# A change to a kernel

A Trainium2 kernel in raw Bass. Each change is traced through the code before it is run; then its result is given, and at the end why.

## The inputs

From the reference program:

~~~python
D_MODEL = 2048
BATCH = 1
SEQ = 256
DEPTH = 1
Q_BLOCK = 128
SWA_HEADS = 8
SWA_KV_HEADS = 2
SWA_HEAD_DIM = 64
SWA_WINDOW = 128
SB_HEADS = 4
SB_HEAD_DIM = 128
NSA_HEADS = 8
NSA_KV_HEADS = 2
NSA_HEAD_DIM = 64
CMP_BLOCK = 32
CMP_STRIDE = 16
CMP_HIDDEN = 256
SEL_BLOCK = 64
SEL_TOPK = 8
NSA_WINDOW = 512
D_FF = -(-8 * D_MODEL // (3 * 256)) * 256
NEG = -1e30
SEL_FORCE = 1e9
RMS_EPS = 1e-6
IN_SPLITS = (
    SWA_HEADS * SWA_HEAD_DIM, SWA_KV_HEADS * SWA_HEAD_DIM, SWA_KV_HEADS * SWA_HEAD_DIM,
    SB_HEADS * SB_HEAD_DIM, SB_HEADS * SB_HEAD_DIM, SB_HEADS * SB_HEAD_DIM,
    NSA_HEADS * NSA_HEAD_DIM,
    NSA_KV_HEADS * NSA_HEAD_DIM, NSA_KV_HEADS * NSA_HEAD_DIM,
    NSA_KV_HEADS * NSA_HEAD_DIM, NSA_KV_HEADS * NSA_HEAD_DIM,
    NSA_KV_HEADS * NSA_HEAD_DIM, NSA_KV_HEADS * NSA_HEAD_DIM,
    3 * NSA_HEADS,
    3 * D_MODEL,
)
N_IN = sum(IN_SPLITS)
kernel_name = "hybrid_swa_stickbreak_nsa_block"
_drawn_inputs = setup_inputs
def setup_inputs(seed: int = 0) -> dict:
    key = jax.random.key(seed)
    ks = jax.random.split(key, 20)
    f32 = jnp.float32
    def nrm(k, shape, fan_in):
        return jax.random.normal(k, shape, f32) * (fan_in ** -0.5)
    def gain(k, shape):
        return 1.0 + 0.02 * jax.random.normal(k, shape, f32)
    cmp_in = CMP_BLOCK * NSA_HEAD_DIM
    w_a = SWA_HEADS * SWA_HEAD_DIM
    w_b = SB_HEADS * SB_HEAD_DIM
    w_c = NSA_HEADS * NSA_HEAD_DIM
    return {
        "x": jax.random.normal(ks[0], (BATCH, SEQ, D_MODEL), f32),
        "norm_mix": gain(ks[1], (DEPTH, D_MODEL)),
        "w_in": nrm(ks[2], (DEPTH, D_MODEL, N_IN), D_MODEL),
        "swa_sinks": 0.5 * jax.random.normal(ks[3], (DEPTH, SWA_HEADS), f32),
        "cmp_pe_k": 0.1 * jax.random.normal(ks[4], (DEPTH, CMP_BLOCK, NSA_HEAD_DIM), f32),
        "cmp_w1_k": nrm(ks[5], (DEPTH, cmp_in, CMP_HIDDEN), cmp_in),
        "cmp_w2_k": nrm(ks[6], (DEPTH, CMP_HIDDEN, NSA_HEAD_DIM), CMP_HIDDEN),
        "cmp_pe_v": 0.1 * jax.random.normal(ks[7], (DEPTH, CMP_BLOCK, NSA_HEAD_DIM), f32),
        "cmp_w1_v": nrm(ks[8], (DEPTH, cmp_in, CMP_HIDDEN), cmp_in),
        "cmp_w2_v": nrm(ks[9], (DEPTH, CMP_HIDDEN, NSA_HEAD_DIM), CMP_HIDDEN),
        "w_branch_swa": nrm(ks[10], (DEPTH, w_a, D_MODEL), w_a),
        "w_branch_sb": nrm(ks[11], (DEPTH, w_b, D_MODEL), w_b),
        "w_branch_nsa": nrm(ks[12], (DEPTH, w_c, D_MODEL), w_c),
        "w_out": nrm(ks[13], (DEPTH, D_MODEL, D_MODEL), D_MODEL),
        "norm_ffn": gain(ks[14], (DEPTH, D_MODEL)),
        "w_gate": nrm(ks[15], (DEPTH, D_MODEL, D_FF), D_MODEL),
        "w_up": nrm(ks[16], (DEPTH, D_MODEL, D_FF), D_MODEL),
        "w_down": nrm(ks[17], (DEPTH, D_FF, D_MODEL), D_FF),
        "norm_final": gain(ks[18], (D_MODEL,)),
    }
def setup_inputs(seed=0):
    import zlib
    import numpy as np
    out = dict(_drawn_inputs(seed))
    spreads = {}
    factors = {'norm_mix': 4.566,
     'swa_sinks': 21.219,
     'cmp_pe_k': 8.0,
     'cmp_pe_v': 2.958,
     'norm_ffn': 4.038,
     'norm_final': 8.078}
    for name, (base, spread) in spreads.items():
        noise = np.random.default_rng([zlib.crc32(name.encode()), seed]).standard_normal(out[name].shape)
        drawn = base * np.exp(spread * noise) if base else spread * noise
        out[name] = jnp.asarray(drawn.astype(out[name].dtype))
    for name, factor in factors.items():
        out[name] = (out[name] * factor).astype(out[name].dtype)
    return out
~~~

## The kernel

This version passes the check below. Parts that the changes do not touch are left out, as marked.

~~~python
from contextlib import ExitStack
import concourse.bass as bass
from concourse import mybir
F32 = mybir.dt.float32
F32R = mybir.dt.float32r
ALU = mybir.AluOpType
ACT = mybir.ActivationFunctionType
AX_X = mybir.AxisListType.X
P = 128
TT = 2
S = TT * P
D = 2048
KD = D // P
W = 512
NC_D = D // W
FF = 5632
KF = FF // P
NC_F = FF // W
HD = 64
HEADS = 8
PAIRS = HEADS // 2
SB_HEADS = 4
N_CMP = 15
NP_CMP = 16
MLP_W = 256
EPS = 1e-6
NEG = -1.0e35
SCALE = 0.125
SB_SCALE = float(128) ** -0.5
QA, KA, VA = 0, 512, 640
QB, KB, VB = 768, 1280, 1792
QC, KCMP, VCMP, KSEL, VSEL, KWIN, VWIN = 2304, 2816, 2944, 3072, 3200, 3328, 3456
GC, NGC = 3584, 24
GATES = 3608
N_PROJ = GATES
WQ = 480
UK = 2
RING = 4
UPC = KD // UK
N_QKV = -(-N_PROJ // WQ)
U_MIX = N_QKV * UPC
U_OUT = U_MIX + 12 * UPC + 12 * 2
U_FFN = U_OUT + NC_D * UPC
LAG = 3
Q4 = W // 2
HALVES = ((0, 6), (6, NC_F))
KH = 4 * max(b - a for a, b in HALVES)
SEVEN = (0, 1, 2, 4, 5, 7)
DOWN_SEVEN = ((1, 4, 6, 9), (1, 4, 7))
DOWN_COLS = ((1, 2, 3), (1, 2))
SIG = 6
LINE = 512
MOVING, STATIONARY = 128, 192
X_PIECES = [(0, W // 2), (W // 2, W)] + [(_c * W, (_c + 1) * W) for _c in range(1, NC_D)]
GATE_COL = [GATES + 2 * D, GATES, GATES + D]
def mix_plan():
    plan, u = [], U_MIX
    for g in range(12):
        plan.append(("gate", g, u))
        u += UPC
        if g >= 5:
            plan.append(("branch", g - 5, u))
            u += 2
    for b in range(7, 12):
        plan.append(("branch", b, u))
        u += 2
    assert u == U_OUT
    return plan
MIX = mix_plan()
CHUNKS = [("qkv", c, c * UPC, UPC) for c in range(N_QKV)]
CHUNKS += [(k, i, u, {"gate": UPC, "branch": 2}[k]) for k, i, u in MIX]
CHUNKS += [("out", c, U_OUT + c * UPC, UPC) for c in range(NC_D)]
Q_FFN = len(CHUNKS)
def ffn_plan():
    plan = []
    for h, (a, b) in enumerate(HALVES):
        for i in range(a, b):
            g, up = ([(what, i, j) for j in range(UPC)] for what in ("gate", "up"))
            plan += g[0:5] if i == a else [last[4], g[0], g[1], g[2], last[5], last[6], last[7], g[3], g[4]]
            plan += [up[0], g[5], g[6], up[1], g[7], up[2], up[3]]
            last = up
        d = [[("down", (h, c), j) for j in range(2 * (b - a))] for c in range(NC_D)]
        plan += [d[0][0], last[4], d[0][1], last[5], d[0][2], last[6], last[7]] + d[0][3:] + d[1] + d[2] + d[3]
    return plan
FFN = ffn_plan()
U_END = U_FFN + len(FFN)
AT = {entry: U_FFN + n for n, entry in enumerate(FFN)}
GATE_END = {AT["gate", i, UPC - 1]: i for i in range(NC_F)}
GATE_END_0 = AT["gate", 0, UPC - 1]
UP_END = {AT["up", i, UPC - 1]: i for i in range(NC_F)}
ACT_T_AT = {AT[("down", (h, 0), 5) if i == b - 1 else ("gate", i + 1, 5)]: i
            for h, (a, b) in enumerate(HALVES) for i in range(a, b)}
ACT_LO_AT = {v if i + 1 in (b for _, b in HALVES) else v + LAG: i for v, i in ACT_T_AT.items()}
KD_H = [2 * (b - a) for a, b in HALVES]
DOWN_END = {AT["down", (h, c), KD_H[h] - 1]: (h, c) for h in range(2) for c in range(NC_D)}
LAST_DOWN = (1, NC_D - 1)
LAST_BANK = 6
def by_sevens(h, c):
    return c in DOWN_COLS[h]
def folded(h, c):
    return sum((g, b) <= (h, c) for g in range(2) for b in DOWN_COLS[g])
def is_seven(u):
    if not U_FFN <= u < U_END:
        return False
    what, i, j = FFN[u - U_FFN]
    if what == "down":
        return by_sevens(*i) and j in DOWN_SEVEN[i[0]]
    return what == "up" and j in SEVEN
SEVENS = [u for u in range(U_FFN, U_END) if is_seven(u)]
N_SEVEN = {u: n for n, u in enumerate(SEVENS)}
DOWN_MID = {AT["down", (h, c), DOWN_SEVEN[h][-1]]: (h, c) for h in range(2) for c in DOWN_COLS[h]}
ACT_SUM_AT = {AT["down", (h, 0), 3 + 2 * n]: (h, n) for h in range(2) for n in range(len(DOWN_SEVEN[h]))}
def act_sums(h, n):
    return h * len(DOWN_SEVEN[0]) + n
def half_of(i):
    return next(h for h, (a, b) in enumerate(HALVES) if a <= i < b)
CHUNK_OF = {}
for _q, (_k, _i, _u, _n) in enumerate(CHUNKS):
    for _j in range(_n):
        CHUNK_OF[_u + _j] = (_q, _j)
MLP_AT = [4, 6]
MLP_PIECE = 4
N_PIECE = KD // MLP_PIECE
BRANCH_END = {i: u + 1 for k, i, u in MIX if k == "branch"}
CMP = 8
N_SOFT = 13
def soft(i):
    if i < CMP:
        return ("sel", "win")[i % 2], i // 2
    return ("cmp", None) if i == CMP else ("swa", i - CMP - 1)
def soft_slot(i):
    return 9 + 3 * i if i <= CMP else 12 + 3 * i
SOFT_AT = {soft_slot(i): i for i in range(N_SOFT)}
PROBS_T_AT = {soft_slot(i) + 5: i for i in range(N_SOFT)}
VALUES_AT = {soft_slot(i) + 6: i for i in range(N_SOFT)}
PREP = [(0, "c", KCMP, 0), (1, "c", VCMP, 1), (2, "q", QC, 0), (3, "q", QC, 1), (4, "k", KSEL, 0), (5, "k", KWIN, 1),
        (34, "q", QA, 0), (35, "q", QA, 1), (36, "k", KA, 0),
        (50, "sq", QB, 0), (51, "sq", QB, 1), (52, "sk", KB, 0), (53, "sk", KB, 1)]
PREP_AT = {p[0]: n for n, p in enumerate(PREP)}
NSA_GATES_SLOT = 3
DVE_OUT = [(NC_D - 1, 0), (0, NC_D - 1)]
ACT_OUT = [(1, 2), (1, 2)]
def stick_slot(h, step):
    return 76 + 6 * h + step
STICK = {}
for _h in range(SB_HEADS):
    for _s in (0, 5, 9):
        STICK.setdefault(stick_slot(_h, _s), []).append((_h, _s))
def merge_T_at(m):
    return BRANCH_END[2 * NC_D + m] + LAG
def out_T_at(m):
    return U_OUT + (m + 1) * UPC - 1 + LAG
def evac_engine(q):
    return "act" if CHUNKS[q][0] == "gate" else "dve"
def evac_count(q):
    return sum(evac_engine(r) == evac_engine(q) for r in range(q + 1))
def width(u):
    return min(WQ, N_PROJ - u // UPC * WQ) if u < U_MIX else W
def landed(u):
    units = range(u % RING, u + 1, RING)
    twice = [v for v in units if v in CHUNK_OF and CHUNKS[CHUNK_OF[v][0]][0] == "branch"
             and CHUNKS[CHUNK_OF[v][0]][1] < 2 * NC_D]
    return 16 * (len(units) + len(twice))
def slope(h):
    return 2.0 ** -(h + 1)
def head(pr, a):
    return pr + PAIRS * a
def build_layer(nc, x_in, norm_mix, w_in, sinks, pe_k, w1_k, w2_k, pe_v, w1_v, w2_v,
                w_br_a, w_br_b, w_br_c, w_out, norm_ffn, w_gate, w_up, w_down, norm_final, out):
    ctx = ExitStack()
    with ctx:
        top = [nc.sbuf_base + (MOVING - nc.sbuf_base) % LINE]
        def at(name, shape, offset, dt=F32):
            return nc.alloc_sbuf_tensor_at(name, [P] + shape, dt, offset=offset)
        def place(name, shape, dt=F32):
            n = 4
            for s in shape:
                n *= s
            n = (n + 31) // 32 * 32
            t = at(name, shape, top[0], dt)
            top[0] += n
            assert top[0] <= nc.sbuf_top, name
            return t
# ... lines 184 to 192 left out
        X = place("x", [TT, D])
        def next_line(phase):
            top[0] += (phase - top[0]) % LINE
# ... lines 196 to 232 left out
        def follow_on(name, shape, dt=F32):
            n = 4
            for d in shape:
                n *= d
            t = at(name, shape, span[0], dt)
            span[0] += n
            assert span[0] <= mid, name
            return t
# ... lines 241 to 248 left out
        t_sum = follow_on("weight_sums", [3, Q4])
        h2S_hi = follow_on("h2_sums_hi", [len(SEVEN), 4, P], F32R)
        h2S_lo = follow_on("h2_sums_lo", [len(SEVEN), 4, P], F32R)
        assert span[0] + 2 * 2 * 16 * P <= mid
        aS = [at("act_sums_%d" % n, [2, 4, P], span[0] + n * 32 * P if n < 2 else low + 8 * KH * S + (n - 2) * 32 * P, F32R)
# ... lines 254 to 265 left out
        blkT = xs[:, 3072:4096].rearrange("p (k m c) -> p k m c", k=KD, m=2)
        sqT = xs[:, 2048:3072].rearrange("p (h s) -> p h s", h=SB_HEADS)
        skT = xs[:, 3072:4096].rearrange("p (h s) -> p h s", h=SB_HEADS)
        rows = sig[:, 0, 0, :].rearrange("p (a c) -> p a c", a=4)
        yacc = merged[:, 0, 0:PAIRS * S].rearrange("p (r s) -> p r s", r=PAIRS)
# ... lines 271 to 274 left out
        s_ln = sc[:, 1, 0, :]
        s_sp = sc[:, 1, 1, :]
        s_arg = pT[:, 0, 0, :]
        s_surv = pT[:, 0, 1, :]
        s_w = pT[:, 1, 0, :]
        bank = [ctx.enter_context(nc.psum_tensor(f"bank{i}", [P, W], F32)) for i in range(8)]
        def sem(name):
            return ctx.enter_context(nc.semaphore(name))
        raw_ready = [sem(f"raw_ready{i}") for i in range(RING)]
        hi_ready = sem("hi_ready")
        first_hi_ready = sem("first_hi_ready")
        lo_ready = sem("lo_ready")
        unit_used = sem("unit_used")
        emptied = {"act": sem("emptied_by_act"), "dve": sem("emptied_by_dve")}
        x_ready = [sem(f"x_ready{i}") for i in range(len(X_PIECES))]
        norm_row_ready = sem("norm_row_ready")
        rows_ready = sem("rows_ready")
        ident_ready = sem("ident_ready")
        gains_full = sem("gains_full")
        gains_ready = sem("gains_ready")
        t_full = sem("transposes_full")
        t_hi = sem("transposed_hi")
        t_lo = sem("transposed_lo")
        squares = sem("squares")
        mean_ready = sem("mean_ready")
        root_ready = sem("root_ready")
        rstd_ready = sem("rstd_ready")
        x_again = sem("x_again")
        consts_ready = sem("consts_ready")
        zeros_ready = sem("zeros_ready")
        w2_ready = sem("w2_ready")
        sinks_ready = sem("sinks_ready")
        prep_full = sem("prep_full")
        prep_done = sem("prep_done")
        q_rows_ready = sem("q_rows_ready")
        nsa_gates = sem("nsa_gates_ready")
        w1_ready = [sem("w1_k_ready"), sem("w1_v_ready")]
        fold_ready = sem("fold_ready")
        sums_full = sem("mlp_sums_full")
        sums_read = sem("mlp_sums_read")
        hidT_full = sem("hiddenT_full")
        hidT_ready = sem("hiddenT_ready")
        mlp_down = sem("mlp_down")
        cmp_ready = sem("compressed_ready")
        scores_full = sem("scores_full")
        scores_sb = sem("scores_masked")
        exps = sem("exps")
        probs = sem("probs")
        probsT_full = sem("probsT_full")
        probsT = sem("probsT")
        values_full = sem("values_full")
        values_read = sem("values_read")
        z_full = sem("stick_z_full")
        z_ready = sem("stick_z_ready")
        z_ln = sem("stick_ln")
# ... lines 330 to 367 left out
        def link(eng, name, ins):
            steps[name] += 1
            ins.then_inc(step_sem[name], 1)
            eng.wait_ge(step_sem[name], steps[name])
        def blocks(w):
            return w.rearrange("(k p) n -> p k n", p=P)
        win_b, wout_b, wg_b, wu_b, wd_b = (blocks(w) for w in (w_in, w_out, w_gate, w_up, w_down))
        br_w = [w_br_c, w_br_a]
        x_b = x_in.rearrange("(t p) d -> p t d", p=P)
        out_b = out.rearrange("(t p) d -> p t d", p=P)
        branch_q = {CHUNKS[q][1]: q for q in range(Q_FFN) if CHUNKS[q][0] == "branch"}
# ... lines 379 to 382 left out
        def _(sp):
            def load(slot, src):
                sp.dma_start(raw[:, slot, :, :], src).then_inc(raw_ready[slot], 16)
            def free(count):
                sp.wait_ge(lo_ready, count)
# ... lines 388 to 410 left out
            def branch_in_pair_order(u, s, j, c):
                src = br_w[s][:, c:c + W].rearrange("(a k p) n -> a p k n", a=2, p=HD)[:, :, UK * j:UK * j + UK, :]
                for a in range(2):
                    sp.dma_start(raw[HD * a:HD * (a + 1), u % RING, :, :], src[a]).then_inc(raw_ready[u % RING], 16)
            def xload(n):
                cols = slice(X_PIECES[n][0], X_PIECES[n][1])
                sp.dma_start(X[:, :, cols], x_b[:, :, cols]).then_inc(x_ready[n], 16)
            for n in range(RING):
                xload(n)
# ... lines 420 to 436 left out
            for u in range(U_FFN, U_END):
                what, i, j = FFN[u - U_FFN]
                free(u - RING + 1)
                if what == "down":
                    k0 = 4 * HALVES[i[0]][0] + UK * j
                    load(u % RING, wd_b[:, k0:k0 + UK, i[1] * W:(i[1] + 1) * W])
# ... lines 443 to 453 left out
        def _(pool):
            def select(t, pattern, base, cm, op, fill):
                return pool.affine_select(out=t, in_=t, compare_op=op, fill=fill, base=base,
                                          pattern=pattern, channel_multiplier=cm)
# ... lines 458 to 484 left out
            select(head_mask[:, :], [[NP_CMP, HEADS]], NP_CMP - 1, -1, ALU.is_ge, 0.0).then_inc(consts_ready, 1)
            for a, src in enumerate((norm_ffn.rearrange("(k p) -> k p", p=P), pe_k.rearrange("(k a) d -> k (a d)", a=2),
                                     pe_v.rearrange("(k a) d -> k (a d)", a=2))):
                pool.dma_start(rows[0:KD, 1 + a, :], src).then_inc(rows_ready, 16)
            w2k_src = w2_k.rearrange("(k p) d -> p k d", p=P)
            pool.dma_start(w2k[:, :, 0, :], w2k_src).then_inc(w2_ready, 16)
            pool.dma_start(w2k[:, :, 1, :], w2k_src).then_inc(w2_ready, 16)
            pool.dma_start(w2v[:, :, :], w2_v.rearrange("(k p) d -> p k d", p=P)).then_inc(w2_ready, 16)
            pool.dma_start(sinkb[:, :], sinks.partition_broadcast(P)).then_inc(sinks_ready, 16)
            pool.wait_ge(t_lo, UPC)
            pool.wait_ge(squares, 2 * NC_D)
            pool.memset(xs[:, 3072:4096], 0.0).then_inc(zeros_ready, 1)
            for n, w in enumerate((w1_k, w1_v)):
                for a in range(N_PIECE):
                    ks = slice(MLP_PIECE * a, MLP_PIECE * (a + 1))
                    pool.wait_ge(unit_used, UPC + 6 * (N_PIECE * n + a))
                    pool.dma_start(w1[n][:, ks, :], blocks(w)[:, ks, :]).then_inc(w1_ready[n], 16)
            for n, col in enumerate((QC, QA)):
                pool.wait_ge(emptied["dve"], -(-KCMP // WQ)) if n == 0 else pool.wait_ge(prep_done, 4)
                for t in range(TT):
                    heads = proj[:, t, col:col + HEADS * HD].rearrange("p (a r d) -> p r a d", a=2, r=PAIRS)
                    last = pool.tensor_copy(q_rows[:, t, :, :, :], heads)
                last.then_inc(q_rows_ready, 1)
            for h in range(SB_HEADS):
                pool.wait_ge(z_sp, h + 1)
                pool.tensor_tensor(s_sp, s_sp, strict[:, :], ALU.mult).then_inc(z_spm, 1)
                pool.wait_ge(z_surv, h + 1)
                if h >= 1:
                    pool.wait_ge(z_val, h)
                pool.tensor_tensor(s_w, s_surv, strict[:, :], ALU.mult).then_inc(z_w, 1)
                if h == SB_HEADS - 1:
                    pool.dma_start(X[:, :, :], x_b).then_inc(x_again, 16)
            pool.wait_ge(unit_used, AT["up", NC_F - 1, UPC - 1] + 1)
            pool.dma_start(gfin[:, :], norm_final.partition_broadcast(P)).then_inc(gfin_ready, 16)
            pool.wait_ge(gfin_ready, 16)
            pool.wait_ge(unit_used, AT["down", LAST_DOWN, 0] + 1)
            for n in range(NC_D - 1):
                pool.wait_ge(squares, 2 * TT * NC_D + TT * (n + 1))
                for t in range(TT):
                    last = pool.tensor_tensor(X[:, t, n * W:(n + 1) * W], X[:, t, n * W:(n + 1) * W],
                                              gfin[:, n * W:(n + 1) * W], ALU.mult)
                last.then_inc(gained, 1)
        @block.tensor
        def _(pe):
            def transpose(dst, src, n=P):
                return pe.transpose(dst, src, ident[0:n, 0:n])
            def products(slot, lhs, pair, first, last, k0, width=W, tiles=tuple(range(TT)), halves=(0, 1), apart=False):
                l_hi, l_lo = lhs
                parts = [(h * Q4, (h + 1) * Q4) for h in halves] if width == W else [(0, width)]
                for k, t, (a, b) in [(k, t, part) for k in range(UK) for t in tiles for part in parts]:
                    moved = apart and t == TT - 1 and a > 0
                    dst = bank[LAST_BANK][:, 0:Q4] if moved else bank[2 * pair + t][:, a:b]
                    x_hi, x_lo = (m[:, k0 + k, t * P:(t + 1) * P] for m in (l_hi, l_lo))
                    w_hi, w_lo = (m[:, slot, k, a:b] for m in (whi, wlo))
                    opening = first and k == 0 and (a == 0 or moved)
                    pe.matmul(dst, x_hi, w_hi, start=opening, stop=False, skip_group_check=True)
                    pe.matmul(dst, x_hi, w_lo, start=False, stop=False, skip_group_check=True)
                    m = pe.matmul(dst, x_lo, w_hi, start=False, stop=last and k == UK - 1, skip_group_check=True)
                return m
            def unit(u, lhs, q, j, n, width=W):
                pe.wait_ge(lo_ready, u + 1)
                m = products(u % RING, lhs, q % 2, j == 0, j == n - 1, UK * j, width)
                m.then_inc(unit_used, 1)
            def pair_free(q):
                if q >= 2:
                    how = evac_engine(q - 2)
                    pe.wait_ge(emptied[how], evac_count(q - 2))
            def straight(u):
# ... lines 553 to 558 left out
                if kind == "branch":
                    s = i // NC_D
                    pe.wait_ge(values_read, (CMP + 1, N_SOFT, N_SOFT + SB_HEADS)[s])
                    lhs = (yT_hi[:, s % 2, :, :], yT_lo[:, s % 2, :, :])
                elif kind == "out":
# ... lines 564 to 571 left out
            def transposes_of_rows(n, b, src):
                for k in range(UK):
                    for t in range(TT):
                        m = transpose(bank[b][:, k * S + t * P:k * S + (t + 1) * P], src[:, t, k * P:(k + 1) * P])
                m.then_inc(t_full, 1)
            def values(i, h, v):
                dst = bank[7][HD * h:HD * (h + 1), :]
                pe.matmul(dst[:, S:2 * S], v[0], pT[:, i % 2, h, 0:S], start=True, stop=False)
                return pe.matmul(dst[:, S + P:2 * S], v[1], pT[:, i % 2, h, S:3 * P], start=False, stop=True)
            def mixer_step(k):
                if k in PREP_AT:
# ... lines 583 to 616 left out
                    m.then_inc(prep_full, 1)
                for n, at_slot in enumerate(MLP_AT):
                    if k == at_slot:
                        pe.wait_ge(prep_done, 2)
# ... lines 621 to 698 left out
                for h, s in STICK.get(k, []):
                    if s == 0:
                        pe.wait_ge(prep_done, len(PREP))
                        if h >= 2:
                            pe.wait_ge(z_ready, h - 1)
# ... lines 704 to 722 left out
            def follow(u):
                mixer_step(u - U_MIX)
                for m in range(NC_D):
                    if u == merge_T_at(m):
                        pe.wait_ge(emptied["dve"], evac_count(branch_q[2 * NC_D + m]))
                        for g in range(2):
# ... lines 729 to 731 left out
                            else:
                                pe.wait_ge(z_ready, SB_HEADS)
                            transposes_of_rows(n, 4 + g, merged[:, :, (4 * m + 2 * g) * P:(4 * m + 2 * g + 2) * P])
                    if u == out_T_at(m):
# ... lines 736 to 742 left out
            def act_transposes(i):
                if i >= 1:
                    pe.wait_ge(aT_lo, 2 * i)
                for t in range(TT):
                    pe.wait_ge(act_full, i * TT + t + 1)
                    for g in range(2):
                        for k in range(UK):
                            m = transpose(bank[4 + g][:, k * S + t * P:k * S + (t + 1) * P],
                                          act_rows[:, t, (2 * g + k) * P:(2 * g + k + 1) * P])
                        if t == TT - 1:
                            m.then_inc(aT_full, 1)
            opened = set()
            def into(i, b, q, lhs, rhs, stop):
                l_hi, l_lo = lhs
                r_hi, r_lo = rhs
                dst = bank[b][:, q * Q4:(q + 1) * Q4]
                pe.matmul(dst, l_hi, r_hi, start=(i, b) not in opened, stop=False, skip_group_check=True)
                opened.add((i, b))
                pe.matmul(dst, l_hi, r_lo, start=False, stop=False, skip_group_check=True)
                return pe.matmul(dst, l_lo, r_hi, start=False, stop=stop, skip_group_check=True)
            def quarters(u, k, c):
                return tuple(m[:, u % RING, k, c * Q4:(c + 1) * Q4] for m in (whi, wlo))
            def block_unit(u, key, lhs, k0, sums, two, three, stop):
                def block(k, t):
                    return tuple(m[:, k0 + k, t * P:(t + 1) * P] for m in lhs)
# ... lines 768 to 775 left out
                def total(r):
                    return tuple(m[:, r, :] for m in sums)
                def extra(r):
                    return tuple(m[:, e, r, :] for m in (ext_hi, ext_lo))
# ... lines 780 to 787 left out
            def up_unit(u, i, j):
                sums = None
                if is_seven(u):
                    n = SEVEN.index(j)
                    if i == 0:
                        pe.wait_ge(h_sum_lo, n + 1)
                    sums = (h2S_hi[:, n, :, :], h2S_lo[:, n, :, :])
                return block_unit(u, ("up", i), (h2T_hi, h2T_lo), UK * j, sums, 2, 3, j == UPC - 1)
            def down_unit(u, h, c, j):
                sums = None
                if is_seven(u):
                    n = DOWN_SEVEN[h].index(j)
                    if c == DOWN_COLS[h][0]:
                        pe.wait_ge(a_sum_lo, act_sums(h, n) + 1)
                    elif n == 0:
                        pe.wait_ge(down_folded, folded(h, c) - 1)
                    sums = (aS[n][:, 0, :, :], aS[n][:, 1, :, :])
                pair = 2 * (c % 2)
                return block_unit(u, ("down", h, c), (actT_hi, actT_lo), UK * j, sums, pair, pair + 1, j == KD_H[h] - 1)
            def ffn_unit(u):
                what, i, j = FFN[u - U_FFN]
                if what == "gate":
# ... lines 810 to 817 left out
                    pe.wait_ge(lo_ready, u + 1)
                    products(u % RING, (h2T_hi, h2T_lo), 0, j == 0, j == UPC - 1, UK * j).then_inc(unit_used, 1)
                elif what == "up":
                    if j == 0 and i == 0:
# ... lines 822 to 827 left out
                    pe.wait_ge(lo_ready, u + 1)
                    up_unit(u, i, j).then_inc(unit_used, 1)
                else:
                    h, c = i
# ... lines 832 to 845 left out
                    if by_sevens(h, c):
                        down_unit(u, h, c, j).then_inc(unit_used, 1)
                        return
                    products(u % RING, (actT_hi, actT_lo), c % 2, j == 0, j == n - 1, UK * j,
                             apart=i == LAST_DOWN).then_inc(unit_used, 1)
            def last_units():
                n = KD_H[1]
                def finishing(t, halves):
                    for j in range(n - RING, n):
                        u = AT["down", LAST_DOWN, j]
                        if t == 0:
                            pe.wait_ge(lo_ready, u + 1)
                        m = products(u % RING, (actT_hi, actT_lo), LAST_DOWN[1] % 2, False, j == n - 1, UK * j,
                                     tiles=(t,), halves=halves, apart=True)
                        if t == TT - 1 and 1 in halves:
                            m.then_inc(unit_used, 1)
                    return m
                finishing(0, (0, 1)).then_inc(tile0_full, 1)
# ... lines 864 to 866 left out
            def warm_up(n):
                for _ in range(n):
                    transpose(bank[7][:, 0:P], ident[:, :])
            warm_up(14)
            def x_transposes(m):
                pe.wait_ge(x_ready[m if m < 2 else m // 2 + 1], 16)
                if m >= 4:
                    pe.wait_ge(t_lo, m - 3)
                transposes_of_rows(m, 4 + m % 4, X[:, :, 2 * m * P:(2 * m + 2) * P])
            def first_pass(x_part, w_part, opening):
                for k in range(UK):
                    for t in range(TT):
                        m = pe.matmul(bank[t][:, 0:WQ], x_part[:, k, t * P:(t + 1) * P], w_part[:, 0, k, 0:WQ],
                                      start=opening and k == 0, stop=False, skip_group_check=True)
                return m
# ... lines 882 to 886 left out
            for u in range(UPC):
                if u == 0:
# ... lines 889 to 895 left out
                    pe.wait_ge(lo_ready, 1)
                    first_pass(hT_hi, wlo, False).then_inc(unit_used, 1)
                else:
                    straight(u)
# ... lines 900 to 907 left out
            with pe.Fori(0, (N_QKV - 2) // 2) as i:
                for c in range(2):
# ... lines 910 to 912 left out
                    for j in range(UPC):
                        u0 = UPC * q0 + j
                        pe.wait_ge(lo_ready, i * (2 * UPC) + (u0 + 1))
                        products(u0 % RING, (hT_hi, hT_lo), q0 % 2, j == 0, j == UPC - 1,
                                 UK * j, WQ).then_inc(unit_used, 1)
            for u in range(U_MIX - UPC, U_FFN):
                straight(u)
# ... lines 920 to 928 left out
        def _(act):
            def split(u):
                s = u % RING
                if u >= RING:
                    act.wait_ge(unit_used, u - RING + 1)
                if is_seven(u):
                    act.wait_ge(w_summed, N_SEVEN[u] + 1)
# ... lines 936 to 939 left out
                if is_seven(u):
                    n = N_SEVEN[u]
                    if n >= 2:
                        act.wait_ge(unit_used, SEVENS[n - 2] + 1)
                    act.activation(ext_hi[:, n % 2, :, :], t_sum[:, :, :], ACT.Copy).then_inc(ext_hi_ready, 1)
            def split_in_loop(u0, rounds, units, cols=W):
                s = u0 % RING
                act.wait_ge(raw_ready[s], rounds * 16 + landed(u0))
                act.wait_ge(unit_used, units + (u0 - RING + 1))
                act.activation(whi[:, s, :, 0:cols], raw[:, s, :, 0:cols], ACT.Copy).then_inc(hi_ready, 1)
            def hi_of_transposed(n, b, dst, gain):
                act.wait_ge(t_full, n + 1)
                src = bank[b][:, :].rearrange("p (k s) -> p k s", k=UK)
                if gain is None:
                    act.activation(dst, src, ACT.Copy).then_inc(t_hi, 1)
                else:
                    for k in range(UK):
                        last = act.activation(dst[:, k, :], src[:, k, :], ACT.Copy, scale=gain[:, k:k + 1])
                    last.then_inc(t_hi, 1)
            def square(t, c, junk, done):
                if done:
                    act.wait_ge(squares, done)
                act.activation(junk[:, :], X[:, t, c * W:(c + 1) * W], ACT.Square,
                               accum_out=sumsq[:, t, c:c + 1]).then_inc(squares, 1)
            def root(n, tiles=slice(0, TT)):
                act.wait_ge(mean_ready, n)
                act.activation(stat[:, 1, tiles], stat[:, 0, tiles], ACT.Sqrt).then_inc(root_ready, 1)
            def gate_silu(v, i):
                act.wait_ge(unit_used, v + 1)
                if i == 0:
                    act.wait_ge(rstd_ready, 2)
                else:
                    act.wait_ge(act_full, i * TT)
                for t in range(TT):
                    last = act.activation(silu[:, t, :], bank[t][:, :], ACT.Silu, scale=rstd[:, t:t + 1])
                last.then_inc(silu_ready, 1)
            def copy_products(v, i):
                act.wait_ge(unit_used, v + 1)
                if i >= 1:
                    act.wait_ge(up_emptied, i)
                if i == HALVES[1][0]:
                    act.wait_ge(down_folded, len(DOWN_COLS[0]))
                act.activation(p_sb[:, :, :].rearrange("p q c -> p (q c)"), bank[6][:, :], ACT.Copy).then_inc(p_copied, 1)
            def copy_down_products(v, h, c):
                act.wait_ge(unit_used, v + 1)
                if c == DOWN_COLS[h][0]:
                    act.wait_ge(a_sum_lo, act_sums(h, len(DOWN_SEVEN[h])))
                else:
                    act.wait_ge(down_folded, folded(h, c) - 1)
                act.activation(p_sb[:, :, :].rearrange("p q c -> p (q c)"), bank[6][:, :], ACT.Copy)\
                   .then_inc(down_copied, 1)
            def hi_of_act_sums(h, n):
                act.wait_ge(a_summed, act_sums(h, n) + 1)
                act.activation(aS[n][:, 0, :, :], a_sum[:, :, :], ACT.Copy).then_inc(a_sum_hi, 1)
            def hi_of_act(i):
                for g in range(2):
                    act.wait_ge(aT_full, 2 * i + g + 1)
                    b0 = 4 * (i - HALVES[half_of(i)][0]) + 2 * g
                    act.activation(actT_hi[:, b0:b0 + 2, :], bank[4 + g][:, :].rearrange("p (k s) -> p k s", k=UK),
                                   ACT.Copy).then_inc(aT_hi, 1)
            def copy_blocks(m, g):
                k0 = 4 * m + 2 * g
                act.wait_ge(t_full, 2 * UPC + 2 * m + g + 1)
                act.wait_ge(h_sum_hi, sum(j < 2 * m + g - 1 for j in SEVEN))
                act.activation(h_sb[:, g, 0, :], bank[4 + g][:, 0:P], ACT.Copy, scale=gainT[:, 1, k0:k0 + 1])
                act.activation(h_sb[:, g, 1, :], bank[4 + g][:, S + P:2 * S], ACT.Copy,
                               scale=gainT[:, 1, k0 + 1:k0 + 2]).then_inc(h_copied, 1)
            def hi_of_sums(n, g):
                act.wait_ge(h_summed, n + 1)
                act.activation(h2S_hi[:, n, :, :], h_sum[:, g, :, :], ACT.Copy).then_inc(h_sum_hi, 1)
            def follow(v):
                q, j = CHUNK_OF.get(v, (0, 0))
                kind, i, _, n = CHUNKS[q]
                if j == n - 1 and kind == "gate":
                    act.wait_ge(unit_used, v + 1)
                    act.wait_ge(rstd_ready, 1)
                    if i >= SIG:
# ... lines 1017 to 1054 left out
            def mixer_step(k):
                if k < 0:
                    return
                if k == NSA_GATES_SLOT:
                    act.wait_ge(emptied["dve"], N_QKV)
                    act.activation(gsig[:, :, :], proj[:, :, GC:GC + NGC], ACT.Sigmoid).then_inc(nsa_gates, 1)
                for n, at_slot in enumerate(MLP_AT):
                    if k == at_slot:
                        act.wait_ge(sums_full, n + 1)
# ... lines 1064 to 1115 left out
            def gains(n, a):
                act.wait_ge(gains_full, n)
                src = bank[2][:, KD * a.start:KD * a.stop].rearrange("p (a k) -> p a k", k=KD)
                act.activation(gainT[:, a, :], src, ACT.Copy).then_inc(gains_ready, 1)
                act.wait_ge(gains_ready, n)
# ... lines 1121 to 1148 left out
            def scale_piece(t, n):
                act.wait_ge(gained, n + 1)
                piece = X[:, t, n * W:(n + 1) * W]
                act.activation(piece, piece, ACT.Copy, scale=rstd[:, t:t + 1]).then_inc(scaled["act"], 1)
# ... lines 1153 to 1156 left out
            for n in ACT_OUT[0]:
                scale_piece(0, n)
            for h, total in enumerate((sumsq[:, 1, c:c + 1], sumsq_end[:, :])):
                act.wait_ge(added, TT * (NC_D + c) + 2 + h)
                act.wait_ge(squares, 2 * TT * NC_D + TT * c + 1 + h)
# ... lines 1162 to 1171 left out
        def _(dve):
            def chain(ins):
                link(dve, "dve", ins)
            def split_unit(slot, count, cols=W):
                dve.wait_ge(hi_ready, count)
                lo, w, hi = (m[:, slot, :, 0:cols] for m in (wlo, raw, whi))
                dve.tensor_tensor(lo, w, hi.bitcast(F32), ALU.subtract).then_inc(lo_ready, 1)
            def sums_of_weights(u):
                n = N_SEVEN[u]
                dve.wait_ge(raw_ready[u % RING], landed(u))
                if n >= 1:
                    dve.wait_ge(ext_ready, n)
                quarter = raw[:, u % RING, :, :].rearrange("p k (c n) -> p (k c) n", c=2)
                chain(dve.tensor_tensor(t_sum[:, 0:2, :], quarter[:, 1:2, :].to_broadcast([P, 2, Q4]), quarter[:, 0:4:3, :],
                                        ALU.subtract))
                chain(dve.tensor_tensor(quarter[:, 1, :], quarter[:, 0, :], t_sum[:, 1, :], ALU.subtract))
                dve.tensor_tensor(t_sum[:, 2, :], quarter[:, 2, :], quarter[:, 1, :], ALU.subtract).then_inc(w_summed, 1)
            def split(u):
                if is_seven(u + 1) and not is_seven(u):
                    sums_of_weights(u + 1)
                split_unit(u % RING, u + 1, width(u))
                if is_seven(u):
                    n = N_SEVEN[u]
                    dve.wait_ge(ext_hi_ready, n + 1)
                    dve.tensor_tensor(ext_lo[:, n % 2, :, :], t_sum[:, :, :], ext_hi[:, n % 2, :, :].bitcast(F32),
                                      ALU.subtract).then_inc(ext_ready, 1)
                if is_seven(u + 1) and is_seven(u):
                    sums_of_weights(u + 1)
            def sums_of_h2(m, g):
                k0 = 4 * m + 2 * g
                gain = [gainT[:, 1, k0 + k:k0 + k + 1] for k in range(UK)]
                dve.wait_ge(h_copied, SEVEN.index(2 * m + g) + 1)
                s1, s2, s3, s4 = (h_sum[:, g, r, :] for r in range(4))
                h11, h22 = (h_sb[:, g, r, :] for r in range(2))
                dve.scalar_tensor_tensor(s3, bank[4 + g][:, P:S], gain[0], h11, ALU.mult, ALU.subtract)
                chain(dve.scalar_tensor_tensor(s1, bank[4 + g][:, P:S], gain[0], h22, ALU.mult, ALU.add))
                chain(dve.tensor_tensor(s2, s1, h11, ALU.subtract))
                dve.scalar_tensor_tensor(s4, bank[4 + g][:, S:S + P], gain[1], s2, ALU.mult,
                                         ALU.subtract).then_inc(h_summed, 1)
            def lo_of_sums(n, g):
                dve.wait_ge(h_sum_hi, n + 1)
                dve.tensor_tensor(h2S_lo[:, n, :, :], h_sum[:, g, :, :], h2S_hi[:, n, :, :].bitcast(F32),
                                  ALU.subtract).then_inc(h_sum_lo, 1)
            def up_rows(v, i):
                dve.wait_ge(unit_used, v + 1)
                dve.wait_ge(p_copied, i + 1)
                if i >= 1:
# ... lines 1219 to 1231 left out
            def sums_of_act(h, n):
                k0 = UK * DOWN_SEVEN[h][n]
                if n >= 2:
                    dve.wait_ge(aT_full, 2 * HALVES[h][1])
# ... lines 1236 to 1244 left out
            def lo_of_act_sums(h, n):
                dve.wait_ge(a_sum_hi, act_sums(h, n) + 1)
                dve.tensor_tensor(aS[n][:, 1, :, :], a_sum[:, :, :], aS[n][:, 0, :, :].bitcast(F32),
                                  ALU.subtract).then_inc(a_sum_lo, 1)
            def quarter_pairs(c):
                blocks = X[:, :, :].rearrange("p t d -> p (t d)").rearrange("p (b n) -> p b n", n=Q4)
                q = 2 * NC_D
                return blocks[:, 2 * c + 1:2 * c + q + 1:q - 1, :], blocks[:, 2 * c:2 * c + q + 2:q + 1, :]
            def fold_down(v, h, c):
                seven = bank[7][:, :].rearrange("p (q c) -> p q c", q=2)
                inner, outer = quarter_pairs(c)
                dve.wait_ge(unit_used, v + 1)
                dve.wait_ge(down_copied, folded(h, c))
                chain(dve.tensor_tensor(u_two[:, :], p_sb[:, 0, :], p_sb[:, 1, :], ALU.add))
                chain(dve.tensor_tensor(u_four[:, :, :], seven, u_two[:, :].unsqueeze(1).to_broadcast([P, 2, Q4]), ALU.add))
                chain(dve.tensor_tensor(p_sb[:, 1, :], seven[:, 0, :], u_four[:, 1, :], ALU.add))
                dve.tensor_tensor(inner, inner, u_four[:, :, :], ALU.add)
                dve.tensor_tensor(outer, outer, p_sb[:, :, :], ALU.add).then_inc(down_folded, 1)
            def lo_of_act(i):
                for g in range(2):
                    dve.wait_ge(aT_hi, 2 * i + g + 1)
                    b0 = 4 * (i - HALVES[half_of(i)][0]) + 2 * g
                    dve.tensor_tensor(actT_lo[:, b0:b0 + 2, :], bank[4 + g][:, :].rearrange("p (k s) -> p k s", k=UK),
                                      actT_hi[:, b0:b0 + 2, :].bitcast(F32), ALU.subtract).then_inc(aT_lo, 1)
            def add_down(v, h, c):
                cols = slice(c * W, (c + 1) * W)
                if (h, c) == LAST_DOWN:
# ... lines 1272 to 1274 left out
                    scale_out(0)
                    for half, src in enumerate((bank[2 * (c % 2) + 1], bank[LAST_BANK])):
                        if half == 0:
                            dve.wait_ge(tile1_half_full, 1)
                        else:
                            dve.wait_ge(unit_used, v + 1)
                        piece = X[:, 1, c * W + half * Q4:c * W + (half + 1) * Q4]
                        dve.tensor_tensor(piece, src[:, 0:Q4], piece, ALU.add).then_inc(added, 1)
# ... lines 1283 to 1291 left out
                if by_sevens(h, c):
                    dve.wait_ge(unit_used, v + 1)
                    dve.wait_ge(down_folded, folded(h, c))
                    for b, quarter in zip((2 * (c % 2), 2 * (c % 2) + 1), quarter_pairs(c)):
# ... lines 1296 to 1298 left out
                for t in range(TT):
                    dve.wait_ge(unit_used, v + 1)
                    dve.tensor_tensor(X[:, t, cols], bank[2 * (c % 2) + t][:, :], X[:, t, cols], ALU.add).then_inc(added, 1)
            def scale_out(t):
                dve.wait_ge(rstd_ready, 3 + t)
                dve.wait_ge(gfin_ready, 16)
                for n in DVE_OUT[t]:
                    piece = X[:, t, n * W:(n + 1) * W]
                    if n == NC_D - 1:
                        last = dve.scalar_tensor_tensor(piece, piece, rstd[:, t:t + 1], gfin[:, D - W:D],
                                                        ALU.mult, ALU.mult)
                    else:
                        dve.wait_ge(gained, n + 1)
                        last = dve.tensor_scalar(piece, piece, rstd[:, t:t + 1], None, ALU.mult)
                    last.then_inc(scaled["dve"], 1)
            def lo_of_transposed(n, b, lo, hi, gain):
                dve.wait_ge(t_hi, n + 1)
                src = bank[b][:, :].rearrange("p (k s) -> p k s", k=UK)
                if gain is None:
                    dve.tensor_tensor(lo, src, hi.bitcast(F32), ALU.subtract).then_inc(t_lo, 1)
                else:
                    for k in range(UK):
                        last = dve.scalar_tensor_tensor(lo[:, k, :], src[:, k, :], gain[:, k:k + 1],
                                                        hi[:, k, :].bitcast(F32), ALU.mult, ALU.subtract)
                    last.then_inc(t_lo, 1)
            def norm(n, done, tiles=slice(0, TT)):
                dve.wait_ge(squares, done)
                total, mean = (stat[:, r, tiles] for r in (2, 0))
                chain(dve.tensor_reduce(out=total, in_=sumsq[:, tiles, :], axis=AX_X, op=ALU.add))
                dve.tensor_scalar(mean, total, 1.0 / D, EPS, ALU.mult, ALU.add).then_inc(mean_ready, 1)
                inverse_root(n, tiles)
            def inverse_root(n, tiles):
                root, y, z = (stat[:, r, tiles] for r in (1, 3, 4))
                dve.wait_ge(root_ready, n)
                chain(dve.reciprocal(y, root))
                for t in range(tiles.start, tiles.stop):
                    y_t = stat[:, 3, t:t + 1]
                    last = dve.scalar_tensor_tensor(stat[:, 4, t:t + 1], y_t, stat[:, 0, t:t + 1], y_t, ALU.mult, ALU.mult)
                chain(last)
                chain(dve.tensor_scalar(z, z, -0.5, 1.5, ALU.mult, ALU.add))
                dve.tensor_tensor(rstd[:, tiles], y, z, ALU.mult).then_inc(rstd_ready, 1)
            def split_y(r, k, src):
                chain(dve.tensor_copy(yT_hi[:, r, k, :], src))
                return dve.tensor_tensor(yT_lo[:, r, k, :], src, yT_hi[:, r, k, :].bitcast(F32), ALU.subtract)
            def empty_projection(pair, cols, w=WQ):
                for t in range(TT):
                    last = dve.tensor_scalar(proj[:, t, cols], bank[2 * pair + t][:, 0:w], rstd[:, t:t + 1], None, ALU.mult)
                last.then_inc(emptied["dve"], 1)
            def follow(v):
                q, j = CHUNK_OF.get(v, (0, 0))
                kind, i, _, n = CHUNKS[q]
                pair = q % 2
                if j == n - 1 and kind == "qkv":
                    dve.wait_ge(unit_used, v + 1)
                    empty_projection(pair, slice(i * WQ, min((i + 1) * WQ, N_PROJ)), width(v))
                if j == n - 1 and kind == "branch":
                    s, c = i // NC_D, i % NC_D
                    dve.wait_ge(unit_used, v + 1)
                    dve.wait_ge(emptied["act"], evac_count(gate_q[i]))
                    cols = slice(c * W, (c + 1) * W)
                    for t in range(TT):
                        dst = merged[:, t, cols] if s == 0 else sig[:, i % SIG, t, :]
                        last = dve.tensor_tensor(dst, bank[2 * pair + t][:, :], sig[:, i % SIG, t, :], ALU.mult)
                    if s > 0:
                        chain(last)
                        last = dve.tensor_tensor(merged[:, :, cols], merged[:, :, cols], sig[:, i % SIG, :, :], ALU.add)
                    last.then_inc(emptied["dve"], 1)
                if j == n - 1 and kind == "out":
                    dve.wait_ge(unit_used, v + 1)
                    dve.wait_ge(x_again, 16)
                    for t in range(TT):
                        last = dve.tensor_tensor(X[:, t, i * W:(i + 1) * W], bank[2 * pair + t][:, :],
                                                 X[:, t, i * W:(i + 1) * W], ALU.add)
                    last.then_inc(emptied["dve"], 1)
                if v in UP_END:
                    up_rows(v, UP_END[v])
                if v in ACT_LO_AT:
                    lo_of_act(ACT_LO_AT[v])
                if v in ACT_SUM_AT:
                    sums_of_act(*ACT_SUM_AT[v])
                if v - 1 in ACT_SUM_AT:
                    lo_of_act_sums(*ACT_SUM_AT[v - 1])
                if v in DOWN_MID:
                    fold_down(v, *DOWN_MID[v])
                if v in DOWN_END:
                    add_down(v, *DOWN_END[v])
                mixer_step(v - U_MIX)
                for m in range(NC_D):
                    for g in range(2):
                        k0 = 4 * m + 2 * g
                        if v == merge_T_at(m):
                            lo_of_transposed(UPC + 2 * m + g, 4 + g, hT_lo[:, k0:k0 + 2, :], hT_hi[:, k0:k0 + 2, :], None)
                        if v == out_T_at(m):
                            lo_of_transposed(2 * UPC + 2 * m + g, 4 + g, h2T_lo[:, k0:k0 + 2, :],
                                             h2T_hi[:, k0:k0 + 2, :], gainT[:, 1, k0:k0 + 2])
                            if 2 * m + g in SEVEN:
                                sums_of_h2(m, g)
# ... lines 1396 to 1421 left out
            def quadrant_sum():
                dve.wait_ge(ident_ready, 1)
                dve.tensor_reduce(out=fold[:, :], in_=ident[:, :].rearrange("p (q c) -> p c q", q=4), axis=AX_X,
                                  op=ALU.add).then_inc(fold_ready, 1)
# ... lines 1426 to 1502 left out
            def mixer_step(k):
# ... lines 1504 to 1507 left out
                if k == 1:
                    quadrant_sum()
                for n, at_slot in enumerate(MLP_AT):
                    if k == at_slot + 4:
                        dve.wait_ge(mlp_down, n + 1)
# ... lines 1513 to 1526 left out
                for h, s in STICK.get(k, []):
# ... lines 1528 to 1537 left out
                    if s == 9:
                        dve.wait_ge(z_val, h + 1)
                        if h == 0:
                            dve.wait_ge(unit_used, BRANCH_END[NC_D - 1] + 1)
                        last = split_y(0, h, bank[7][:, 0:S])
                        last.then_inc(values_read, 1)
# ... lines 1544 to 1565 left out
            with dve.Fori(0, (N_QKV - 2) // 2) as i:
                for c in range(2):
                    for j in range(UPC):
                        u0 = UPC + c * UPC + j
                        split_unit(u0 % RING, i * (2 * UPC) + (u0 + 1), WQ)
                        if j == LAG - 1:
                            dve.wait_ge(unit_used, i * (2 * UPC) + UPC * (1 + c))
                            empty_projection(c, bass.ds(i * (2 * WQ) + c * WQ, WQ))
            dve.wait_ge(consts_ready, 1)
# ... lines 1575 to 1586 left out
_OUT = (1, S, D)
def kernel(x, norm_mix, w_in, swa_sinks, cmp_pe_k, cmp_w1_k, cmp_w2_k, cmp_pe_v, cmp_w1_v, cmp_w2_v,
# ... lines 1589 to 1601 left out
    for name, a in arrays.items():
        ap = nc.dram_tensor(name, a.shape, mybir.dt.from_np(a.dtype), kind="ExternalInput").ap()
        args.append(ap if name == "in_norm_final" else ap[0])
    res = nc.dram_tensor("out", _OUT, F32, kind="ExternalOutput").ap()
# ... lines 1606 to 1609 left out
~~~

## The check

Each version is built for the chip and then run in the instruction-level simulator with its race detector on. The run must end, and the outputs must be finite and agree with the reference within bounds. A version can fail by a data race, a semaphore race, a deadlock, NaN or inf, wrong values, a read of memory that it has not written, or a refusal by the build. The simulator fills memory that was never written with NaN and refuses most reads of bytes that still belong to an earlier tile.

## Change 1, to the kernel above

~~~diff
--- before.py
+++ after.py
@@ -46,7 +46,7 @@
 HALVES = ((0, 6), (6, NC_F))
 KH = 4 * max(b - a for a, b in HALVES)
 SEVEN = (0, 1, 2, 4, 5, 7)
-DOWN_SEVEN = ((1, 4, 6, 9), (1, 4, 7))
+DOWN_SEVEN = ((1, 4, 6, 9), (2, 5, 7))
 DOWN_COLS = ((1, 2, 3), (1, 2))
 SIG = 6
 LINE = 512
@@ -109,7 +109,8 @@
 SEVENS = [u for u in range(U_FFN, U_END) if is_seven(u)]
 N_SEVEN = {u: n for n, u in enumerate(SEVENS)}
 DOWN_MID = {AT["down", (h, c), DOWN_SEVEN[h][-1]]: (h, c) for h in range(2) for c in DOWN_COLS[h]}
-ACT_SUM_AT = {AT["down", (h, 0), 3 + 2 * n]: (h, n) for h in range(2) for n in range(len(DOWN_SEVEN[h]))}
+ACT_SUM_AT = {AT["down", (0, 0), 3 + 2 * n]: (0, n) for n in range(4)}
+ACT_SUM_AT.update({AT["down", (1, c), j]: (1, n) for n, (c, j) in enumerate([(0, 4), (0, 7), (1, 1)])})
 def act_sums(h, n):
     return h * len(DOWN_SEVEN[0]) + n
 def half_of(i):
@@ -299,7 +300,7 @@
         mean_ready = sem("mean_ready")
         root_ready = sem("root_ready")
         rstd_ready = sem("rstd_ready")
-        x_again = sem("x_again")
+        x_again = [sem("x_again_%d" % n) for n in range(NC_D)]
         consts_ready = sem("consts_ready")
         zeros_ready = sem("zeros_ready")
         w2_ready = sem("w2_ready")
@@ -512,8 +513,9 @@
                 if h >= 1:
                     pool.wait_ge(z_val, h)
                 pool.tensor_tensor(s_w, s_surv, strict[:, :], ALU.mult).then_inc(z_w, 1)
-                if h == SB_HEADS - 1:
-                    pool.dma_start(X[:, :, :], x_b).then_inc(x_again, 16)
+            for c in range(NC_D):
+                pool.wait_ge(unit_used, U_OUT - UPC + 3 * c)
+                pool.dma_start(X[:, :, c * W:(c + 1) * W], x_b[:, :, c * W:(c + 1) * W]).then_inc(x_again[c], 16)
             pool.wait_ge(unit_used, AT["up", NC_F - 1, UPC - 1] + 1)
             pool.dma_start(gfin[:, :], norm_final.partition_broadcast(P)).then_inc(gfin_ready, 16)
             pool.wait_ge(gfin_ready, 16)
@@ -1365,7 +1367,7 @@
                     last.then_inc(emptied["dve"], 1)
                 if j == n - 1 and kind == "out":
                     dve.wait_ge(unit_used, v + 1)
-                    dve.wait_ge(x_again, 16)
+                    dve.wait_ge(x_again[i], 16)
                     for t in range(TT):
                         last = dve.tensor_tensor(X[:, t, i * W:(i + 1) * W], bank[2 * pair + t][:, :],
                                                  X[:, t, i * W:(i + 1) * W], ALU.add)
~~~

### Trace

1. Hunks in diff order.
   - `DOWN_SEVEN[1]` goes from (1, 4, 7) to (2, 5, 7). It touches the `k0` of the activation sums, `is_seven`, `SEVENS`, `DOWN_MID`, banks 2, 3, 6, 7 and `aS[0..2]`.
   - `ACT_SUM_AT` for half 1 goes from column 0 units 3, 5, 7 to (0,4), (0,7), (1,1). Half 0 is written out as 3, 5, 7, 9, as before.
   - `x_again` becomes four semaphores.
   - The Pool reload of `X` becomes four column DMAs, issued after the stick loop at `unit_used` thresholds.
   - The DVE "out" branch waits on `x_again[i]`.

2. Constants. `N_QKV` = 8, so `U_MIX` = 64 and `U_OUT` = 64 + 96 + 24 = 184. `U_FFN` = 184 + 32 = 216. `HALVES` = ((0,6),(6,11)) and `KD_H` = [12, 10]. Half 1 units 2, 5, 7 exist, and three entries match three sums, so `act_sums(1, n)` stays 4, 5, 6 and the total stays 7.

3. Are the activation blocks complete when summed? Unit 2 of half 1 covers blocks 4 and 5, from i = 7. Unit 5 covers blocks 10 and 11, from i = 8. Unit 7 covers 14 and 15, from i = 9. `ACT_LO_AT` puts the lo parts of i = 7, 8, 9 at gate i+1 unit 5 plus LAG, all before half 1's down unit 3. `lo_of_act` waits `aT_hi`, so the hi parts are finished too. Only i = 10 comes late, at (1,0) unit 5, and its blocks 16..19 are units 8 and 9, in no sum. Closed.

4. Is the lo step adjacent to the sum step? `if v - 1 in ACT_SUM_AT` needs v+1 to be followed. From (1,0) unit 3 on the plan is contiguous: `d[0][3:] + d[1] + ...`. The followed pairs are therefore (0,4)/(0,5), (0,7)/(0,8), (1,1)/(1,2). No two sums overlap in the single `a_sum`: the lo at (0,5) reads it before the sum at (0,7), and waits `a_sum_hi`, which orders ScalarE's read. At v = (0,5) `lo_of_act(10)` comes first and then `lo_of_act_sums(1,0)`. The former needs `aT_hi` from ScalarE's step for v = 5, the latter `a_sum_hi`. ScalarE's calling lines are left out; they do not decide this on printed evidence.

5. Does PE wait for each sum, and can that wait be met? Column 1 is `DOWN_COLS[1][0]`, so units 2, 5, 7 wait `a_sum_lo` >= 5, 6, 7. The increments come from DVE follows of (0,5), (0,8), (1,2). Taking follows LAG = 3 behind the splits, as the names suggest (the driver lines are left out), the last comes after the split of (1,1) unit 5. That split needs ScalarE's `whi`, which waits `unit_used` for (1,1) unit 1. Its ext copy waits for `SEVENS[n-2]`, which is (0,3) unit 9 of half 0, done long before. Unit 5 loads after `free(u - RING + 1)`. The third sum thus needs PE only through (1,1) unit 1, so there is no cycle at unit 7.

6. Ext buffers in a middle trip: (1,1) unit 7 reuses the slot of unit 2, and (1,2) unit 2 reuses that of unit 5. Both are held by `act.wait_ge(unit_used, SEVENS[n - 2] + 1)`. `t_sum` is reused only after `ext_ready` n. No two of 2, 5, 7 are neighbours, so `sums_of_weights(u + 1)` always runs from a non-seven split and precedes the hi copy through `w_summed`.

7. Banks 6 and 7 open in column 1 at unit 2 rather than unit 1. The previous reader is `up_rows(10)` at the end of up 10, before (1,0) unit 3. `a_sum_lo` >= 5 is incremented later on DVE, and ScalarE's bank 6 copy was awaited by `p_copied`. Start flags go by `opened`, keyed `("down", h, c)`, so the first product into each bank still carries start. The Trainium skill's PSUM page says a start clears the bits of the whole bank; all quarters of one bank share the key, so only the first product clears. The body of `block_unit` is partly left out and unchanged.

8. The column's products close at unit 7, as before, so `DOWN_MID`, `fold_down` and the release of bank 6 for `LAST_DOWN` do not move. `copy_down_products` waits `a_sum_lo` >= `act_sums(1, 3)` = 7. The third lo is at DVE follow (1,1) unit 2, ahead of unit 7's fold in DVE order. ScalarE would block here only if its hi copy came after this wait; that copy belongs to step (1,1) unit 1 or its neighbour, ahead of unit 7. Closed.

9. `aS[0..2]` are overwritten in half 1 while half 0's readers may be active? The last reader is (0,3) unit 9. By half 1 (0,4), ScalarE has passed `split` waits on later `unit_used` values, and the writes are no earlier than before. `n >= 2` also waits `aT_full` >= 22, met by the transposes at (1,0) unit 5.

10. Is something else now in front of the third sum? `add_down` of (1,0) ends at (0,9), and ScalarE's squares of that column could fall before it. The squares' junk buffer and the placement of `a_sum` are left out. No printed alias shows a conflict; this remains an unseen spot.

11. `X` reload: is `X` free? The old DMA followed `z_surv` >= 4 and Pool's multiply for h = 3, at slot 99 (unit 163). The new DMAs stand after the whole loop, so every old wait is kept, and add `unit_used` >= 176, 179, 182, 185. They are strictly later, so earlier scratch readers stay ordered.

12. Does any reader of `X` come too soon? Out chunk i ends at unit 191, 199, 207, 215, and DVE waits `x_again[i]` >= 16 before the add. Each semaphore has one DMA and one threshold, so no shared count. The skill's DMA page says only the full 16 means the data has landed, and this is what is awaited. `out_T_at(m)` comes after chunk m, whose add PE can await via `emptied`; that line is left out. Column m's transposes touch columns mW..(m+1)W only. Later DMAs write other columns.

13. Can Pool block? Threshold 185 needs unit 184, which depends on `x_again` nowhere. PE's earliest need of an out-chunk evacuation is chunk 2, at unit 200. Pool's next wait, up 10's last unit, is later still. The slices `X[:, :, c*W:(c+1)*W]` and `x_b[...]` match as [128, 2, 512], the same form as `xload`. Three more semaphores are a small growth.

14. Weighing. No printed line gives a race, a cycle or a wrong operand. The riskiest new access is the PE read of `aS[2]` at (1,1) unit 7, produced only at follow (1,1) units 1 and 2. It is closed by `pe.wait_ge(a_sum_lo, act_sums(h, n) + 1)`. The remaining doubt is a hidden alias of the sum scratch, or a left-out use of `x_again`. The expectation is that the version passes.

Verdict before the run: it passes the check (chance of passing: 84 in 100).

### Result

The version passed the check. It also gave the right result on a Trainium2 chip.

## Why change 1 passed

A near version failed with a semaphore race:

~~~text
SemaphoreRace: DVE (I-15848) waits for semaphore $127 x_again >= 16, which can be met by Pool (I-1247) (incremented it to 16) and also by Pool (I-1253) (incremented it to 64): on hardware the wait may pass after either.
~~~

From that version to this one:

~~~diff
--- before.py
+++ after.py
@@ -301,5 +301,5 @@
         root_ready = sem("root_ready")
         rstd_ready = sem("rstd_ready")
-        x_again = sem("x_again")
+        x_again = [sem("x_again_%d" % n) for n in range(NC_D)]
         consts_ready = sem("consts_ready")
         zeros_ready = sem("zeros_ready")
@@ -516,5 +516,5 @@
             for c in range(NC_D):
                 pool.wait_ge(unit_used, U_OUT - UPC + 3 * c)
-                pool.dma_start(X[:, :, c * W:(c + 1) * W], x_b[:, :, c * W:(c + 1) * W]).then_inc(x_again, 16)
+                pool.dma_start(X[:, :, c * W:(c + 1) * W], x_b[:, :, c * W:(c + 1) * W]).then_inc(x_again[c], 16)
             pool.wait_ge(unit_used, AT["up", NC_F - 1, UPC - 1] + 1)
             pool.dma_start(gfin[:, :], norm_final.partition_broadcast(P)).then_inc(gfin_ready, 16)
@@ -1368,5 +1368,5 @@
                 if j == n - 1 and kind == "out":
                     dve.wait_ge(unit_used, v + 1)
-                    dve.wait_ge(x_again, 16 * (i + 1))
+                    dve.wait_ge(x_again[i], 16)
                     for t in range(TT):
                         last = dve.tensor_tensor(X[:, t, i * W:(i + 1) * W], bank[2 * pair + t][:, :],
~~~

The place most easily broken is the reload of `X`. One DMA became four, issued by Pool behind `pool.wait_ge(unit_used, U_OUT - UPC + 3 * c)`, that is at 176, 179, 182 and 185. Those waits order the issues. No printed wait makes one transfer land before the next is issued.

The near version put all four on one `x_again`, and DVE waited `16 * (i + 1)`. The message names the wait `>= 16`, column 0's. It can be met by Pool I-1247, which brings the count to 16, and also by Pool I-1253, which brings it to 64, the total of four increments of 16. A passed wait therefore does not prove that column 0 landed.

The rule comes from the message and from the Trainium skill's DMA page: two DMAs in flight on one semaphore can fill each other's count, because each engine adds its 1 separately, so each slot in flight that is awaited separately needs its own semaphore.

Here `.then_inc(x_again[c], 16)` and `dve.wait_ge(x_again[i], 16)` give each semaphore one DMA and one threshold, and 16 is its full count. The reloads stay behind the stick loop and unit 184 needs no reload, so Pool cannot block the chain. The moved sums are held by `pe.wait_ge(a_sum_lo, act_sums(h, n) + 1)`.

The trace in hindsight. Step 12 decided it: "one DMA and one threshold, so no shared count".

False steps:
- Step 1, "banks 2, 3, 6, 7": the list leaves out banks 0 and 1, which column (1,2) uses, since `pair = 2 * (c % 2)` is 0 there. The conclusion does not change.
- Step 5, "which is (0,3) unit 9 of half 0": for (1,1) unit 5, `SEVENS[n - 2]` is up 10 unit 7. It also finishes earlier, so the conclusion stands.
- Step 9, "The last reader is (0,3) unit 9": that unit reads `aS[3]`. For `aS[0..2]` the last is (0,3) unit 6.
- Step 13, "chunk 2, at unit 200": `out_T_at(0)` is 194, where the transposes likely need chunk 0's add (wait left out). Unit 184 still precedes it.

Step 14 ranked `aS[2]` riskiest; the near run failed on `x_again`.

Steps 4, 5, 8 and 10 leaned on left-out lines, and step 11's slot 99 was a guess. The pass settles those doubts for the simulator, and the chip run gave the right result.

To carry over. When one DMA is split into several that may be in flight together, check that each transfer awaited separately has its own semaphore and that the wait is for its full 16. Cumulative thresholds below the total, on one semaphore that such transfers share, do not show which transfer landed.
